# A change to a kernel

A Trainium2 kernel in raw Bass. Each change is traced through the code before it is run; then its result is given, and at the end why.

## The inputs

From the reference program:

~~~python
D_MODEL = 1024
BATCH = 1
SEQ = 512
DEPTH = 1
MIX_WIDTH = D_MODEL
DA_HEADS = 4
DA_QK_DIM = 64
DA_V_DIM = 2 * DA_QK_DIM
DA_WIDTH = DA_HEADS * DA_V_DIM
RET_HEADS = 4
RET_QK_DIM = 64
RET_V_DIM = 2 * RET_QK_DIM
RET_WIDTH = RET_HEADS * RET_V_DIM
Q_BLOCK = 128
RET_CHUNK = 128
EPS = 1e-6
DA_Q_COLS = DA_HEADS * 2 * DA_QK_DIM
DA_K_COLS = DA_HEADS * 2 * DA_QK_DIM
DA_V_COLS = DA_WIDTH
DA_G_COLS = DA_WIDTH
RET_Q_COLS = RET_HEADS * RET_QK_DIM
RET_K_COLS = RET_HEADS * RET_QK_DIM
RET_V_COLS = RET_WIDTH
RET_G_COLS = RET_WIDTH
IN_WIDTH = DA_Q_COLS + DA_K_COLS + DA_V_COLS + DA_G_COLS + RET_Q_COLS + RET_K_COLS + RET_V_COLS + RET_G_COLS
CONV_WIDTH = D_MODEL
CONV_K = 3
N_Q_HEADS = 16
N_KV_HEADS = 4
HEAD_DIM = 64
ATTN_WIDTH = N_Q_HEADS * HEAD_DIM
KV_WIDTH = N_KV_HEADS * HEAD_DIM
WINDOW = 128
BLOCK = 128
N_BRANCHES = 2
NEG_INF = -1e30
IN_COLS = sum(IN_SIZES)
SPLIT_POINTS = tuple(int(c) for c in np.cumsum(IN_SIZES)[:-1])
_drawn_inputs = setup_inputs
def setup_inputs(seed=0):
    out = dict(first_inputs(seed))
    for name, value in second_inputs(seed + 1).items():
        if name != "x":
            out[name + "_2"] = value
    return out
def setup_inputs(seed=0):
    import zlib
    import numpy as np
    out = dict(_drawn_inputs(seed))
    spreads = {}
    factors = {'norm_w': 3.102,
     'q_norm_w': 8.0,
     'k_norm_w': 8.0,
     'lambda_q1': 64.0,
     'lambda_q2': 3.71,
     'lambda_k2': 5.695,
     'subln_w': 8.0,
     'q_norm_g_2': 39.417,
     'k_norm_g_2': 33.595,
     'sinks_2': 64.0,
     'gate_b_2': 64.0,
     'norm_g_2': 3.589}
    for name, (base, spread) in spreads.items():
        noise = np.random.default_rng([zlib.crc32(name.encode()), seed]).standard_normal(out[name].shape)
        drawn = base * np.exp(spread * noise) if base else spread * noise
        out[name] = __import__('jax').numpy.asarray(drawn.astype(out[name].dtype))
    for name, factor in factors.items():
        out[name] = (out[name] * factor).astype(out[name].dtype)
    return out
~~~

## The kernel

This version passes the check below. Parts that the changes do not touch are left out, as marked.

~~~python
from contextlib import ExitStack
import concourse.bass as bass
from concourse import mybir
F32 = mybir.dt.float32
F32R = mybir.dt.float32r
I32 = mybir.dt.int32
ALU = mybir.AluOpType
ACT = mybir.ActivationFunctionType
AXX = mybir.AxisListType.X
P = 128
S = 512
ST = S // P
D = 1024
KC = D // P
EPS = 1e-6
# ... lines 16 to 18 left out
DA_HEADS = 4
# ... lines 20 to 91 left out
            (TRA, [("w_in", 1536 + P * j) for j in range(4)]), (TRA, [("w_in", 3072 + P * j) for j in range(4)]),
            (NAT, [("w_out", 0)]), (NAT, [("w_out", 512)]),
            (NAT, [("w_in_2", K2)]), (NAT, [("w_in_2", Q2)]), (NAT, [("w_in_2", Q2 + 512)]),
            (TRA, [("w_in_2", Z2 + P * j) for j in range(4)]),
            (TRA, [("w_in_2", Z2 + 512 + P * j) for j in range(4)])][u]
    if u < U_COUT:
        t = u - U_CONV
        return TRA, [("w_in_2", c + P * t) for c in (CV, CC, CB, CZ)]
    return TRA, [("w_conv_out_2", P * (4 * (u - U_COUT) + j)) for j in range(4)]
UNIT = [unit_columns(u) for u in range(UNITS)]
NATURAL_BEFORE = [sum(UNIT[v][0] == NAT for v in range(u)) for u in range(UNITS)]
# ... lines 103 to 109 stand in the diff
SO_SUM_AT = (AOUT - 4, AOUT - 3, AOUT - 3, AOUT - 2)
SO_HI_AT = ((AOUT - 1, 0), (AOUT - 1, 1), (AOUT, 0), (AOUT, 1))
SO_LOW_AT = ((AOUT, 0), (AOUT, 1), (AOUT + 1, 1), (AOUT + 2, 1))
XS_HOOKS = (7, 7, 8, 9)
XD_HOOKS = (10, 11, 12, 13, 14, 15, 16, 18)
TURNS = [("KT", U_Q, 0, 3), ("QT", U_V, 0, 4), ("KT2", U_Q20, 0, 3), ("QT2", U_Q21, 0, 3), ("QT2", U_Z0, 4, 4)]
def steps_after(n, half):
    out = []
    i = 2 * n + half
    if i == 0:
        out.append(("XT", 2))
    if 0 <= i < 5:
# ... lines 122 to 141 left out
    for kind, unit, first, later in TURNS:
        j = 2 * (n - 4 * unit) + half - later
        if 0 <= j < 4:
            out.append((kind, first + j))
    i = 2 * (n - 4 * U_KV) + half
    out += [("XS", s) for s in range(ST) if XS_HOOKS[s] == i]
    if i in XD_HOOKS:
        out.append(("XD", XD_HOOKS.index(i)))
    if (n, half) == (4 * U_RQK + 1, 0):
        out.append(("DECAYS", 0))
# ... lines 152 to 157 stand in the diff
        out.append(("TW", g - 2))
    if 0 <= g < DA_STEPS:
        out.append(("S", g))
    if 1 <= g < DA_STEPS + 1:
        out.append(("W", g - 1))
    if 3 <= g < DA_STEPS + 3 and g % ST == (ST - 1 + 3) % ST:
        out.append(("AN", (g - 3) // ST))
# ... lines 165 to 173 stand in the diff
            out += [("KV", h), ("RS", h)]
        if 1 <= h < RET_HEADS + 1:
            out.append(("RA", h - 1))
    finals = {21: 0, 22: 1, 23: 2, 25: 3, 27: 4, 29: 5, 32: 6, 34: 7}
    if g in finals:
        out.append(("F", finals[g]))
    if g - 1 in finals:
        out.append(("FL", finals[g - 1]))
    if g in RET_NORMS:
        out.append(("RB", RET_NORMS.index(g)))
# ... lines 184 to 219 left out
def build(nc, a):
    with ExitStack() as ctx:
        def sb(name, shape, dt=F32, stack=ctx):
            return stack.enter_context(nc.sbuf_tensor(name, shape, dt))
        def sem(name):
            return ctx.enter_context(nc.semaphore(name))
# ... lines 226 to 250 left out
        rs_v = sb("rs_v", [P, 32]); rs_y = sb("rs_y", [P, 32]); rs_t = sb("rs_t", [P, 32])
# ... lines 252 to 263 left out
        one = ExitStack()
        scoring = ExitStack()
        q_stack = sb("q_stack", [P, 2 * DA_HEADS, S], F32R, stack=scoring)
        scoring.close()
        rk_own = sb("rk_own", [P, RET_HEADS, S], stack=one)
        q_decT = sb("q_decT", [P, RET_HEADS, S], stack=one)
# ... lines 270 to 272 left out
        va = sb("va", [P, ST, 512], stack=one)
        rqk = sb("rqk", [P, ST, 512], stack=one)
        prob = sb("prob", [P, 2, 2, S], stack=one)
# ... lines 276 to 278 left out
        rqT = sb("rqT", [P, 2, S], stack=one)
        sq = sb("sq", [P, S], stack=one)
        th = sb("th", [P, S], stack=one)
        rs_row_1 = sb("rs_row_1", [P, S], stack=one)
        o_raw = sb("o_raw", [P, 4, ST, P], stack=one)
        vr = sb("vr", [P, ST, 512], stack=one)
        gT = sb("gT", [P, KC, S], stack=one)
        mix_hi = sb("mix_hi", [P, KC, S], F32R, stack=one)
        mix_lo = sb("mix_lo", [P, KC, S], F32R, stack=one)
        k_hi2, k_lo2 = mix_hi, mix_lo
        table = sb("table", [P, 2, TAB], stack=one)
        diff = sb("diff", [P, TAB], stack=one)
        k_decay = sb("k_decay", [P, ST, RET_HEADS, 2, HD], stack=one)
        dmat = sb("dmat", [P, RET_HEADS, P], stack=one)
        decays = sb("decays", [P, 2, RET_HEADS, P], stack=one)
        lam_s = sb("lam_s", [P, 2], stack=one); lam_e = sb("lam_e", [P, 2], stack=one); neg_lam = sb("neg_lam", [P, 1], stack=one)
        first_use = sb("first_use", [P, 1], stack=one)
        lam_j = sb("lam_j", [P, HD], stack=one)
# ... lines 297 to 302 stand in the diff
        rec = sb("rec", [P, 8, 2], stack=one); lam_rec = sb("lam_rec", [P, 2, 1], stack=one)
        one.close()
        stage = prob[:].rearrange("p a b s -> p (a b) s")
        two = ExitStack()
        x1 = sb("x1", [P, ST, D], stack=two)
        gating = ExitStack()
        gT2 = sb("gT2", [P, KC, S], stack=gating)
        gating.close()
        part = sb("part", [P, KC, S], stack=two)
        convolved = ExitStack()
        yc_hi = sb("yc_hi", [P, KC, S], F32R, stack=convolved)
# ... lines 314 to 434 left out
        def halves(c):
            return (slice(0, HD), slice(HD, P))[::1 - 2 * c]
# ... lines 437 to 469 left out
        dec_abs = sem("dec_abs"); dec_exp = sem("dec_exp")
        lam_sum = sem("lam_sum"); lam_exp = sem("lam_exp")
        weights_ready = sem("weights_ready")
        sq_done = sem("sq_done"); sq_used = sem("sq_used")
        heads_done = sem("heads_done")
        qk_hi_done = sem("qk_hi_done")
        qk2_hi_done = sem("qk2_hi_done")
        t_done = sem("t_done"); t_free = sem("t_free")
        scores_done = sem("scores_done"); score_read = sem("score_read")
        neg_max = sem("neg_max"); exp_done = sem("exp_done"); weight_done = sem("weight_done")
# ... lines 480 to 486 stand in the diff
        th_done = sem("th_done"); mix_hi_done = sem("mix_hi_done"); mixed = sem("mixed")
        scores2 = sem("scores2"); score2_copied = sem("score2_copied"); score2_read = sem("score2_read"); neg_max2 = sem("neg_max2")
        exp2_done = sem("exp2_done"); weight2_done = sem("weight2_done")
        rec2_done = sem("rec2_done")
        v2_hi_done = sem("v2_hi_done"); pT_done = sem("pT_done"); pT_hi_done = sem("pT_hi_done"); pT_split = sem("pT_split")
        av2_done = sem("av2_done")
        o2_low = sem("o2_low")
        o2_summed = sem("o2_summed")
        o2_gated = sem("o2_gated")
        o2_split = sem("o2_split"); yc_done = sem("yc_done"); merged = sem("merged")
        cv_zero = sem("cv_zero")
        act_chain = sem("act_chain"); dve_chain = sem("dve_chain"); pool_chain = sem("pool_chain")
# ... lines 499 to 537 left out
        def _(sp):
# ... lines 539 to 559 left out
            for i in range(1, 4):
                cols_i = slice(256 * i, 256 * i + 256)
# ... lines 562 to 579 left out
            def load_x_again(i):
                if i == 0:
                    sp.wait_ge(av_done, DA_STEPS + RET_HEADS)
                h, pair = divmod(i, 2)
                tiles, columns = slice(2 * pair, 2 * pair + 2), slice(512 * h, 512 * h + 512)
                sp.dma_start(x1[:, tiles, columns],
                             a["x"][0, 256 * pair:256 * pair + 256, columns].rearrange("(t p) d -> p t d", p=P)).then_inc(x_again[h], 16)
# ... lines 587 to 603 left out
                    t = 2 * row + s
                    sp.dma_start(a["out"][0, t * P:(t + 1) * P, col * 512:(col + 1) * 512],
                                 x1[:, t, col * 512:(col + 1) * 512]).then_inc(out_written, 16)
            sp.wait_ge(out_written, 16 * 2 * ST)
        @block.gpsimd
        def _(pool):
            pool.memset(ident[:], 0.0).then_inc(pool_chain, 1)
            pool.wait_ge(pool_chain, 1)
            pool.affine_select(out=ident[:], in_=ident[:], compare_op=ALU.not_equal, fill=1.0, base=0,
                               pattern=[[-1, P]], channel_multiplier=1).then_inc(setup, 1)
            pool.iota(table[:, 0, :].bitcast(I32), pattern=[[1, TAB]], base=-CENTRE, channel_multiplier=-1).then_inc(setup, 1)
# ... lines 615 to 624 stand in the diff
                raw, hi, _ = ring(n)
# ... lines 626 to 631 stand in the diff
                    blocks = blocks[:1]
                pool.wait_ge(pT_hi_done, m + 1)
                if m:
                    pool.wait_ge(av2_done, m)
                for c, (op, base, pattern, step) in enumerate(blocks):
                    pool.affine_select(out=pT_hi[:, c, :, :], in_=pT[:, 0, :, :], compare_op=op, fill=0.0,
                                       base=base, pattern=pattern, channel_multiplier=step)
                pool.wait_ge(pT_done, m + 1)
                for c, (op, base, pattern, step) in enumerate(blocks):
                    last = pool.affine_select(out=pT_lo[:, c, :, :], in_=pT[:, 1, :, :], compare_op=op, fill=0.0,
# ... lines 642 to 673 left out
            pool.wait_ge(raw_landed[0], 16)
            pool.tensor_scalar(w_hi[:, 0, 512:D], w_raw[:, 0, 512:D], 1.0, 1.0, ALU.mult, ALU.mult).then_inc(hi_done, 1)
            for n in range(1, SLOTS - 1):
                round_piece(n)
            for n in range(GATES):
                for half in range(2):
                    if half == 1:
                        for m in ROUNDED_AT.get(n, ()):
                            if not AOUT <= m < COUT:
                                round_piece(m)
# ... lines 684 to 689 stand in the diff
                    if SO_SUM_AT[i] == n:
                        attended_sum(i)
                if n in SUM_AT:
                    gather(SUM_AT.index(n))
            for m in ROUNDED_AT[GATES]:
                round_piece(m)
            for n in LOW_BY_DMA:
                gather_low(n)
        @block.scalar
        def _(act):
# ... lines 700 to 702 left out
            def done(ins):
                chain[0] += 1
                ins.then_inc(act_chain, 1)
                act.wait_ge(act_chain, chain[0])
            def take_xt(m):
# ... lines 708 to 711 left out
                act.activation(x_raw[b][0][:, c, :], xt_banks[c % 4], ACT.Copy, scale=norm_cols[:, m:m + 1]).then_inc(xt_hi_done, 1)
# ... lines 713 to 718 left out
            act.activation(first_use[:], ident[:, 0:1], ACT.Copy)
# ... lines 720 to 728 left out
            def distance_table(h):
                act.activation(table[:, h % 2, :], diff[:], ACT.Abs, scale=2.0 ** (-8.0 * (h + 1) / DA_HEADS)).then_inc(distance_done, 1)
            def round_out(n):
                raw, hi, _ = ring(n)
                act.wait_ge(raw_landed[slot_of(n)], 16 * landings(n))
                wait_room(act, n)
                act.activation(hi, raw, ACT.Copy).then_inc(out_hi_done, 1)
            def round_block(n):
                raw, hi, _ = ring(n)
                act.wait_ge(raw_landed[slot_of(n)], 16 * landings(n))
                wait_room(act, n)
                act.activation(hi, raw, ACT.Copy).then_inc(block_hi_done, 1)
                if n in LOW_BY_DMA:
                    act.wait_ge(block_hi_done, n - ROUNDED_BY_ACT + 1)
                    act.activation(ring(n)[2], hi.bitcast(F32), ACT.Copy, scale=-1.0).then_inc(minus_done, 1)
            def take_first(c):
# ... lines 745 to 748 left out
                act.activation(u_sum, gate_banks[7 * c % 8], ACT.Copy).then_inc(u_copied, 1)
            def take_first_out(pair):
# ... lines 751 to 754 left out
                act.activation(u_sum, out_bank(7 * pair), ACT.Copy).then_inc(out_first, 1)
            def take_tanh(c, r):
                act.wait_ge(combined, 7 * c + COMBINED[(S4, A22)[r]])
                for h in range(2):
                    for g in range(2):
                        t = KC * g + c + 4 * h
                        x = logit[:, r, h, g, :]
                        last = act.activation(x, x, ACT.Tanh, bias=half_b[:, t:t + 1], scale=0.5 - h)
                last.then_inc(logits_done, 1)
            def round_merged(c, r):
                act.wait_ge(gated, 6 * c + 3 * r + 3)
                act.activation(pair_of(m_hi, c, r)[:, r:2, :], pair_of(part, c, r)[:, r:2, :], ACT.Copy).then_inc(m_hi_done, 1)
            def gate_step(x):
# ... lines 768 to 784 left out
                if PRODUCTS + 1 <= x < PRODUCTS + 3:
                    for k in (2 * (x - PRODUCTS - 1), 2 * (x - PRODUCTS - 1) + 1):
                        act.wait_ge(s_summed, k + 1)
                        for t in (k, k + 4):
                            act.activation(s_hi[:, t, :], part[:, t, :], ACT.Copy).then_inc(s_hi_done, 1)
            last_tanh = ()
            def take_low(m):
# ... lines 792 to 794 left out
                for odd in range(2):
                    act.activation(o2_sum[odd * HD:(odd + 1) * HD, :, :], o2_heads(slice(HD, P), odd), ACT.Copy).then_inc(o2_low, 1)
            def take_retention(m):
                act.wait_ge(rt_done, m + 1)
                if m == 0:
                    act.wait_ge(halves_set, 4)
                if m == 2:
                    act.wait_ge(av_done, DA_STEPS)
                if m < 2:
                    for c in range(2):
                        last = act.activation(rk_own[:, 2 * m + c, :], score[:, m % 2, :], ACT.Copy, scale=half_of[:, c:c + 1])
                else:
                    last = act.activation(rqT[:, m - 2, :], score[:, m % 2, :], ACT.Copy)
                last.then_inc(rt_free, 1)
            for n in range(PIECES):
                for half in range(2):
                    for kind, m in STEPS[(n, half)]:
                        if kind == "RT":
                            take_retention(m)
                    for u, j in tiles_done(n, half):
# ... lines 815 to 818 left out
                        if u in (U_K, U_Q):
# ... lines 820 to 824 left out
                            act.activation(stage[:, j, :], b, ACT.Copy, scale=rs_x[:, 0, j:j + 1]).then_inc(evacuated[j], 1)
                        elif u == U_V:
                            act.wait_ge(t_done, T_USE[("KT", 3)] + 1)
                            act.activation(va[:, j, :], b, ACT.Copy, scale=rs_x[:, 0, j:j + 1]).then_inc(evacuated[j], 1)
                        elif u == U_RQK:
                            act.wait_ge(t_done, T_USE[("KT", 3)] + 1)
                            act.activation(rqk[:, j, 0:256], b[:, 0:256], ACT.Copy, scale=rs_x[:, 0, j:j + 1])
                            act.activation(rqk[:, j, 256:512], b[:, 256:512], ACT.Copy, scale=rs_k[:, j:j + 1]).then_inc(evacuated[j], 1)
                        elif u == U_RV:
                            act.activation(vr[:, j, :], b, ACT.Copy, scale=rs_x[:, 0, j:j + 1]).then_inc(evacuated[j], 1)
                        elif u in (U_GA, U_GR):
# ... lines 836 to 839 left out
                            act.activation(th[:], gT[:, g, :], ACT.Tanh, scale=0.5).then_inc(th_done, 1)
                        elif u in (U_O0, U_O1):
# ... lines 842 to 845 left out
                            act.activation(sq[:], x1[:, j, h * 512:(h + 1) * 512], ACT.Square,
                                           accum_out=ssq_half[:, j, h:h + 1]).then_inc(ssq_done, 1)
                        elif u == U_KV:
                            act.wait_ge(rs_done, 2)
                            done(act.activation(stage2[:, j, 0:256], b[:, 0:256], ACT.Copy, scale=rs_x[:, 1, j:j + 1]))
                            act.activation(v2[:, j, :, 0, :],
                                                b[:, 256:512].rearrange("p (h d) -> p h d", h=KV_HEADS),
                                                ACT.Copy, scale=rs_x[:, 1, j:j + 1]).then_inc(v2_hi_done, 1)
                            square(sq2[:, 0:256], stage2[:, j, 0:256])
                        elif u in (U_Q20, U_Q21):
# ... lines 856 to 858 left out
                            act.activation(held[:, j, :], b, ACT.Copy, scale=rs_x[:, 1, j:j + 1]).then_inc(evacuated[j], 1)
                            wait_evacuated(act, u, j)
                            square(sq2[:], held[:, j, :])
                        elif U_CONV <= u < U_COUT and j == 0:
                            if u > U_CONV:
                                wait_evacuated(act, u - 1, 1)
                            act.activation(vt[:], b, ACT.Copy).then_inc(evacuated[0], 1)
                        else:
                            if u >= U_COUT:
                                t = 4 * (u - U_COUT) + j
                                act.wait_ge(out_combined, OUT_PIECES)
                                act.activation(part[:, t, :], b, ACT.Copy, scale=0.5).then_inc(evacuated[j], 1)
# ... lines 871 to 876 left out
                            act.activation(th2[:], b, ACT.Tanh, scale=0.5).then_inc(th_done, 1)
                    if n == FINAL + 2 * A11 + 1:
                        wait_block(act, A11, half)
                        act.wait_ge(combined, 7 * PAIRS)
                        act.activation((th2, acc)[half][:], block_banks[0][half], ACT.Copy).then_inc(p1_copied, 1)
                    if n >= GATES and half == 1:
                        gate_step(n - GATES)
                    if (n, half) in SO_HI_AT:
                        product, after_sums = ((S2, 3), (S1, 1), (S4, 4), (S3, 2))[SO_HI_AT.index((n, half))]
                        act.wait_ge(so_summed, after_sums)
                        act.activation(sum_of_attended(product)[0], raw_sum(product), ACT.Copy).then_inc(so_hi_done, 1)
# ... lines 888 to 892 left out
                    if half == 1 and COUT + 2 <= n < COUT + 6:
                        q = n - COUT - 2
                        act.wait_ge(sx_summed, (4, 6, 8, 10)[q])
                        act.activation(quarter(sx_hi, *SX_AT[q]), quarter(sx, *SX_AT[q]), ACT.Copy).then_inc(sx_hi_done, 1)
                    if (n, half) in ((4 * U_K + 3, 1), (4 * U_Q + 3, 1)):
                        for j in range(ST):
                            wait_evacuated(act, n // 4, j)
                            square((sq, th)[j % 2][:], stage[:, j, :], 2)
                    for kind, m in STEPS[(n, half)]:
# ... lines 902 to 906 left out
                        elif kind == "RS_ROW":
                            act.wait_ge(rs_turned, m + 1)
                            act.activation(rs_row_1[:], bank_o[:], ACT.Copy).then_inc(rs_row_done, 1)
                        elif kind == "XS":
                            act.wait_ge(rs_done, 2)
                            act.activation(xs[:, :, m * P:(m + 1) * P], x1[:, m, :].rearrange("p (k d) -> p k d", k=KC),
                                           ACT.Copy, scale=rs_x[:, 1, m:m + 1]).then_inc(xs_done, 1)
                        elif kind == "XD":
                            act.wait_ge(xd_done, m + 1)
                            act.activation(xt_hi[:, m, :], xd_banks[m % 3], ACT.Copy, scale=norm_cols[:, KC + m:KC + m + 1]).then_inc(xd_hi_done, 1)
                        elif kind == "PARAMS":
                            act.wait_ge(dec_abs, 1)
                            act.activation(dec_e[:], dec_a[:], ACT.Exp, scale=-1.0).then_inc(dec_exp, 1)
                            act.wait_ge(lam_sum, 1)
                            act.activation(lam_e[:], lam_s[:], ACT.Exp).then_inc(lam_exp, 1)
                        elif kind == "KT":
# ... lines 923 to 925 left out
                            for mp in range(2):
                                here, there = halves(mp)
                                for r in (here, there):
                                    last = act.activation(k_hi2[r, 2 * m + mp, :], turn_banks[m % 2][here, :], ACT.Copy, scale=kw[here, :])
                                last.then_inc(qk_hi_done, 1)
                        elif kind == "QT":
                            act.wait_ge(t_done, T_USE[(kind, m)] + 1)
                            for mp in range(2):
                                here, _ = halves(mp)
                                act.activation(q_stack[here, 2 * m + mp, :], bank_t[here, :], ACT.Copy, scale=qws[here, :]).then_inc(qk_hi_done, 1)
                        elif kind == "TW":
# ... lines 937 to 939 left out
                            act.activation(wT[:, m % 2, :], bank_t[:], ACT.Copy).then_inc(t_free, 1)
                        elif kind == "S":
# ... lines 942 to 946 left out
                            if m % ST == 0 and ST <= m < DA_STEPS - ST:
                                distance_table(m // ST + 1)
                        elif kind == "RA" or kind == "AV" and m % ST == ST - 1:
                            h = m // ST if kind == "AV" else DA_HEADS + m
                            act.wait_ge(av_done, m + 1 if kind == "AV" else DA_STEPS + m + 1)
                            if h >= 4:
                                act.wait_ge(t_done, T_USE[("F", h - 4)] + 1)
                            o = o_raw[:, h % 4, :, :].rearrange("p i v -> p (i v)")
                            if kind == "AV":
                                for i in range(ST):
                                    last = act.activation(o_raw[:, h, i, :], bank_o[:, i * P:(i + 1) * P], ACT.Copy,
                                                          scale=rec[:, (m - m % ST + i) % 8, 0:1])
                                last.then_inc(o_free, 1)
                            else:
# ... lines 961 to 966 stand in the diff
                        elif kind == "KT2":
                            act.wait_ge(t_done, T_USE[(kind, m)] + 1)
                            act.activation(k2_hi[:, m, :], bank_t[:], ACT.Copy, scale=k2w).then_inc(qk2_hi_done, 1)
                        elif kind == "QT2":
                            act.wait_ge(t_done, T_USE[(kind, m)] + 1)
                            for c in range(2):
                                here, _ = halves(c)
                                act.activation(q2(2 * m + c)[here, :, :], bank_t[here, :].rearrange("p (s q) -> p s q", s=ST),
                                               ACT.Copy, scale=q2ws[here, :]).then_inc(qk2_hi_done, 1)
                        elif kind == "S2":
                            if m >= KV_HEADS:
                                act.wait_ge(scores2, m + 1)
                                act.wait_ge(t_done, T_USE[("TP", m - 2)] + 1)
                                act.activation(own_scores(prob2[:, m % 2, :, 0:P]), two_keys(1), ACT.Copy).then_inc(score2_copied, 1)
# ... lines 981 to 987 left out
                        elif kind == "W2":
                            act.wait_ge(rec2_done, m + 1)
                            for r in range(GROUP):
                                last = act.activation(prob2[:, m % 2, r, 0:P], prob2[:, m % 2, r, 0:P], ACT.Copy, scale=rec2[:, m % 4, r:r + 1])
# ... lines 992 to 994 left out
                        elif kind == "OS":
                            act.wait_ge(o2_gated, WIN_STEPS)
                            tokens = slice(0, 256 if m < 4 else S)
                            act.activation(o2_hi[:, m, tokens], gT2[:, m, tokens], ACT.Copy).then_inc(o2_hi_done, 1)
                        elif kind == "TP":
# ... lines 1000 to 1002 left out
                            act.activation(pT[:, 0, :, :], bank_t[:].rearrange("p (r x) -> p r x", r=GROUP), ACT.Copy).then_inc(pT_hi_done, 1)
# ... lines 1004 to 1009 left out
                        act.wait_ge(decay_arg, 1)
                        act.activation(ret_c[:], ret_c[:], ACT.Exp).then_inc(decay_done, 1)
                    if (n, half) == (4 * U_RQK + 2 + RET_HEADS, 0):
                        act.wait_ge(decay_arg, 1 + RET_HEADS)
                        act.activation(dmat[:], dmat[:], ACT.Exp).then_inc(decay_done, 1)
                        act.activation(decays[:], decays[:], ACT.Exp).then_inc(decay_done, 1)
        @block.vector
        def _(dve):
            chain = [0]
            def done(ins):
# ... lines 1020 to 1034 stand in the diff
                dve.scalar_tensor_tensor(out=x_raw[b][1][:, c, :], in0=xt_banks[c % 4], scalar=norm_cols[:, m:m + 1],
                                         in1=x_raw[b][0][:, c, :].bitcast(F32), op0=ALU.mult, op1=ALU.subtract).then_inc(xt_split, 1)
            def split_piece(n):
                if AOUT <= n < COUT:
                    dve.wait_ge(out_hi_done, n - AOUT + 1)
                elif n < ROUNDED_BY_ACT:
                    dve.wait_ge(hi_done, n + 1 - (OUT_PIECES if n >= COUT else 0))
                else:
                    dve.wait_ge(block_hi_done, n - ROUNDED_BY_ACT + 1)
                raw, hi, lo = ring(n)
                dve.tensor_tensor(lo, raw, hi.bitcast(F32), ALU.subtract).then_inc(w_split, 1)
            dve.memset(sq[:], 0.0).then_inc(warm_ready, 1)
# ... lines 1047 to 1089 left out
            def prepare_decays():
                dve.wait_ge(diff_done, 1)
                minus_p = diff[:, CENTRE:CENTRE + 1]
                for c in range(2):
                    here, there = halves(c)
                    dve.memset(half_of[here, c:c + 1], 1.0).then_inc(halves_set, 1)
                    dve.memset(half_of[there, c:c + 1], 0.0).then_inc(halves_set, 1)
# ... lines 1097 to 1114 left out
            def head_sums(dst, buf, heads):
                sums[0] += 1
                dve.wait_ge(sq_done, sums[0])
                dve.tensor_reduce(dst, buf.rearrange("p (h d) -> p h d", h=heads), AXX, ALU.add).then_inc(sq_used, 1)
# ... lines 1119 to 1122 left out
            def take_tiles(n, half):
                for u, j in tiles_done(n, half):
                    b = bank(u, j)
                    if u in (U_K, U_Q, U_KV, U_Q20, U_Q21):
                        heads = 4 if u == U_KV else 8
                        st, buf = (stage, sq) if u < U_KV else (stage3 if u == U_Q21 else stage2, sq2)
# ... lines 1129 to 1133 left out
                        for i in {0: (), 1: (), 2: (0, 1, 2), 3: (3,)}[j] if u in (U_K, U_Q) else (j,):
                            src = th if u in (U_K, U_Q) and i % 2 else buf
                            head_sums(rs_v[:, heads * i:heads * i + heads], src[:, 0:heads * HD], heads)
                        if j == 3:
                            dve.wait_ge(sq_used, sums[0])
                            rsqrt(4 * heads, HD)
                            for s in range(ST):
                                y = rs_y[:, heads * s:heads * s + heads]
                                src = st[:, s, 0:heads * HD].rearrange("p (h d) -> p h d", h=heads)
                                if u == U_K:
                                    dve.tensor_tensor(k_heads[:, s, :].rearrange("p (h d) -> p h d", h=heads), src,
                                                      y.unsqueeze(2).broadcast_to([P, heads, HD]), ALU.mult).then_inc(heads_done, 1)
                                elif u == U_KV:
                                    dst = k_dup[:, s, :]
                                    dve.tensor_tensor(
                                        dst.rearrange("p (h c d) -> p h c d", h=heads, c=2),
                                        src.unsqueeze(2).broadcast_to([P, heads, 2, HD]),
                                        y.unsqueeze(2).unsqueeze(3).broadcast_to([P, heads, 2, HD]), ALU.mult).then_inc(heads_done, 1)
                                else:
                                    dve.tensor_tensor(src, src, y.unsqueeze(2).broadcast_to([P, heads, HD]),
# ... lines 1154 to 1229 left out
            def input_sums(q):
                x = [[[quarter(t, row, col).bitcast(F32) for t in (xt_hi, xt_lo)] for col in range(2)] for row in range(2)]
                s1, s2, s4, s3 = (quarter(sx, *at) for at in SX_AT)
                def add(out, one, other, op):
                    dve.tensor_tensor(out, one, other, op).then_inc(sx_summed, 1)
                    sx_count[0] += 1
                    dve.wait_ge(sx_summed, sx_count[0])
                def minus(out, one, other):
                    dve.scalar_tensor_tensor(out=out, in0=one, scalar=-1.0, in1=other, op0=ALU.mult, op1=ALU.subtract).then_inc(sx_summed, 1)
# ... lines 1239 to 1300 left out
            def gate_step(x):
                c, i = divmod(x, 7)
                ended = c - 1 if 0 < c <= PAIRS else None
                if i == 0 and ended is not None:
# ... lines 1305 to 1307 left out
                if i == 1 and ended is not None:
                    merged_low(ended, 1)
                if i == 2 and ended is not None:
# ... lines 1311 to 1332 left out
            def add_blocks(product, s):
# ... lines 1334 to 1339 left out
                def add(i, out, one, other, op=ALU.add):
                    if added(product, s, i) > 1:
                        dve.wait_ge(x_added, added(product, s, i) - 1)
                    dve.tensor_tensor(out, one, other, op).then_inc(x_added, 1)
# ... lines 1344 to 1363 left out
            def take_steps(n, half):
                for kind, m in STEPS[(n, half)]:
                    if kind == "XT":
                        take_xt_low(m)
                    elif kind == "RS_X":
                        dve.wait_ge(ssq_done, ST + 2 * ST * m)
                        if m == 0:
                            done(dve.tensor_copy(rs_v[:, 0:ST], ssq[:]))
                        else:
                            done(dve.tensor_tensor(rs_v[:, 0:ST], ssq_half[:, :, 0], ssq_half[:, :, 1], ALU.add))
                        rsqrt(ST, D)
                        if m == 0:
                            dve.tensor_scalar(rs_k[:], rs_y[:, 0:ST], QK_SCALE, None, ALU.mult)
                        dve.tensor_copy(rs_x[:, m, :], rs_y[:, 0:ST]).then_inc(rs_done, 1)
                        if m == 0:
                            dve.memset(ones, 1.0)
                            dve.tensor_tensor(diag.rearrange("p (s r) -> p s r", s=ST), ident[:].unsqueeze(1).broadcast_to([P, ST, P]),
                                              rs_y[:, 0:ST].unsqueeze(2).broadcast_to([P, ST, P]), ALU.mult).then_inc(diag_done, 1)
# ... lines 1382 to 1392 left out
                    elif kind in ("KT", "QT"):
                        for mp in range(2):
                            here, there = halves(mp)
                            dve.wait_ge(qk_hi_done, 2 * T_USE[(kind, m)] + mp + 1)
                            dst, high, scale = (k_lo2, k_hi2, kw) if kind == "KT" else (q_stack, q_stack, qws)
                            b = turn_banks[m % 2 if kind == "KT" else 0]
                            for r in ((here, there) if kind == "KT" else (there,)):
                                low = dve.scalar_tensor_tensor(out=dst[r, 2 * m + mp, :], in0=b[here, :], scalar=scale[here, :],
# ... lines 1401 to 1443 left out
                        dve.scalar_tensor_tensor(out=prob[:, sl, 0, :], in0=prob[:, sl, 1, :], scalar=lam_rec[:, sl, 0:1],
                                                 in1=prob[:, sl, 0, :], op0=ALU.mult, op1=ALU.add).then_inc(weight_done, 1)
                    elif kind == "RN":
                        dve.wait_ge(decay_done, 1)
                        if m == 0:
                            for j in range(ST):
                                wait_evacuated(dve, U_RQK, j)
                        dve.tensor_tensor(k_decay[:, :, :, m, :], rqk[:, :, 256:512].rearrange("p s (h d) -> p s h d", h=RET_HEADS),
                                          ret_c[:, m, :].unsqueeze(1).unsqueeze(3).broadcast_to([P, ST, RET_HEADS, HD]),
                                          ALU.mult).then_inc(ret_scaled, 1)
# ... lines 1454 to 1460 stand in the diff
                                last = dve.tensor_tensor(q_decT[d * HD:(d + 1) * HD, h, :].rearrange("p (s q) -> p s q", s=ST),
                                                         score[here, m % 2, :].rearrange("p (s q) -> p s q", s=ST),
                                                         decays[here, d, h, :].unsqueeze(1).broadcast_to([HD, ST, P]), ALU.mult)
                        last.then_inc(q_decayed, 1)
                    elif kind == "KV":
                        kv, state = ([t[:, c * P:(c + 1) * P] for c in range(ST)] for t in (score[:, 0, :], prob[:, m % 2, 1, :]))
                        f, b = slice(0, HD), slice(HD, P)
                        dve.wait_ge(kr_done, 2 * m + 1)
                        if m < 2:
                            dve.wait_ge(weight_done, DA_STEPS)
                        else:
                            dve.wait_ge(av_done, DA_STEPS + m - 1)
# ... lines 1473 to 1484 left out
                    elif kind == "RS":
                        dve.wait_ge(kr_done, 2 * m + 2)
                        if m == 0:
                            dve.wait_ge(decay_done, 2)
                        if m < 2:
                            dve.wait_ge(t_done, T_USE[("TW", DA_STEPS - 1)] + 1)
                        dve.tensor_tensor(prob[:, m % 2, 0, :].rearrange("p (c q) -> p c q", c=ST), score[:, 1, :].rearrange("p (c q) -> p c q", c=ST),
                                          dmat[:, m, :].unsqueeze(1).broadcast_to([P, ST, P]), ALU.mult).then_inc(kr_free, 1)
                    elif kind == "AN":
                        h = m
# ... lines 1495 to 1512 stand in the diff
                        dve.scalar_tensor_tensor(out=gT[:, m, :], in0=bank_t[:], scalar=sub_s[:, 0:1] if m < DA_HEADS else 0.5,
                                                 in1=gT[:, m, :], op0=ALU.mult, op1=ALU.mult).then_inc(t_free, 1)
                    elif kind == "FL":
                        dve.wait_ge(mix_hi_done, m + 1)
                        dve.tensor_tensor(mix_lo[:, m, :], gT[:, m, :], mix_hi[:, m, :].bitcast(F32), ALU.subtract).then_inc(mixed, 1)
                    elif kind == "S2":
                        i, j = divmod(m, KV_HEADS)
                        if m == 0:
                            dve.wait_ge(setup_mask, 1)
                        dve.wait_ge(scores2, m + 1)
# ... lines 1523 to 1531 left out
                        else:
                            dve.wait_ge(score2_copied, m - KV_HEADS + 1)
                            for b in range(2):
                                last = dve.copy_predicated(prob2[:, m % 2, b::2, 0:P],
                                                           mask[:, P:2 * P].bitcast(I32).unsqueeze(1).broadcast_to([P, 2, P]),
# ... lines 1537 to 1554 left out
                    elif kind == "AG":
# ... lines 1556 to 1558 left out
                        for odd in range(2):
                            r = slice(odd * HD, (odd + 1) * HD)
                            dve.wait_ge(o2_low, 2 * m + odd + 1)
                            dve.tensor_tensor(o2_sum[r, :, :], o2_heads(slice(0, HD), odd), o2_sum[r, :, :], ALU.add).then_inc(o2_summed, 1)
# ... lines 1563 to 1565 left out
                    elif kind == "OS":
                        dve.wait_ge(o2_gated, WIN_STEPS)
                        dve.wait_ge(o2_hi_done, m + 1)
                        tokens = slice(0, 256 if m < 4 else S)
# ... lines 1570 to 1615 left out
        def _(pe):
# ... lines 1617 to 1638 left out
            def step(kind, m):
# ... lines 1640 to 1703 left out
                elif kind == "RT":
                    if m < 2:
                        pe.wait_ge(score_read, 2 * DA_STEPS)
                    else:
                        pe.wait_ge(rt_free, m - 1)
                    if m == 0:
                        for j in range(ST):
                            wait_evacuated(pe, U_RQK, j)
                    for s in range(ST):
                        if m < 2:
                            src = rqk[:, s, 256 + m * P:256 + (m + 1) * P]
                        else:
                            src = rqk[:, s, (m - 2) * P:(m - 1) * P]
                        last = pe.transpose(score[:, m % 2, s * P:(s + 1) * P], src, ident[:])
                    last.then_inc(rt_done, 1)
# ... lines 1719 to 1725 stand in the diff
                    else:
                        pe.wait_ge(kr_free, 2 * m - 1)
                    for c in range(ST):
                        last = pe.matmul(score[:, 0, c * P:(c + 1) * P], k_decay[:, c, m, :, :].rearrange("p c d -> p (c d)"),
                                         vr[:, c, m * P:(m + 1) * P], start=True, stop=True)
                    last.then_inc(kr_done, 1)
# ... lines 1732 to 1737 stand in the diff
                    last.then_inc(kr_done, 1)
                elif kind == "RA":
                    pe.wait_ge(kr_free, 2 * m + 2)
                    pe.wait_ge(o_free, DA_HEADS + m)
                    for c in range(ST):
                        tile = slice(c * P, (c + 1) * P)
                        pe.matmul(bank_o[:, tile], prob[:, m % 2, 0, tile], vr[:, c, m * P:(m + 1) * P], start=True, stop=False)
                        last = pe.matmul(bank_o[:, tile], q_decT[:, m, tile], prob[:, m % 2, 1, tile], start=False, stop=True)
                    last.then_inc(av_done, 1)
                elif kind == "F":
                    pe.wait_ge(o_normed, m + 1)
                    transposes((kind, m), [o_raw[:, m % 4, i, :] for i in range(ST)], quarters(bank_t))
# ... lines 1750 to 1756 left out
                elif kind == "S2":
                    i, j = divmod(m, KV_HEADS)
                    keys = slice(max(i - 1, 0) * P, (i + 1) * P)
                    width = P if i == 0 else 2 * P
# ... lines 1761 to 1764 left out
                    for r in range(GROUP):
                        dst = score[:, r % 2, (r // 2) * 256:(r // 2) * 256 + width]
# ... lines 1767 to 1772 left out
                elif kind == "AV2":
                    i, j = divmod(m, KV_HEADS)
                    pe.wait_ge(pT_split, m + 1)
                    if m == 0:
                        for s in range(ST):
                            wait_evacuated(pe, U_KV, s)
                        pe.wait_ge(o_free, DA_HEADS + RET_HEADS)
# ... lines 1780 to 1787 left out
            def keep_busy(count):
                for _ in range(count):
                    pe.matmul(bank(U_K, 3)[:, 0:256], sq[:, 0:P], sq[:, 0:256], start=True, stop=True)
# ... lines 1791 to 1966 left out
~~~

## The check

Each version is built for the chip and then run in the instruction-level simulator with its race detector on. The run must end, and the outputs must be finite and agree with the reference within bounds. A version can fail by a data race, a semaphore race, a deadlock, NaN or inf, wrong values, a read of memory that it has not written, or a refusal by the build. The simulator fills memory that was never written with NaN and refuses most reads of bytes that still belong to an earlier tile.

## Change 1, to the kernel above

~~~diff
--- before.py
+++ after.py
@@ -103,7 +103,7 @@
 DA_STEPS = DA_HEADS * ST
 WIN_STEPS = ST * KV_HEADS
 DA_FIRST = 4 * U_RQK
-RET_FIRST = DA_STEPS + 4
+RET_FIRST = DA_STEPS + 5
 RET_NORMS = (RET_FIRST + 3, RET_FIRST + 5, RET_FIRST + 9, RET_FIRST + 11)
 WIN_FIRST = 4 * U_Z0 + 5
 X_AGAIN_AT = range(4 * U_O0 + 3, 4 * U_O0 + 7)
@@ -152,6 +152,9 @@
     if half == 0 and 4 * U_RQK + 2 <= n < 4 * U_RQK + 2 + RET_HEADS:
         out.append(("DMAT", n - 4 * U_RQK - 2))
     g = 2 * (n - DA_FIRST) + half
+    x = 2 * (g - DA_STEPS - 1)
+    if 0 <= x < 4:
+        out += [("RT", x), ("RT", x + 1)]
     if 3 <= g < DA_STEPS + 3:
         out.append(("AV", g - 3))
     if 2 <= g < DA_STEPS + 2:
@@ -165,9 +168,6 @@
     out += [("ON", h) for h in range(DA_HEADS) if g == DA_STEPS + 3 + h // 2]
     if g in (10, 11):
         out.append(("RN", g - 10))
-    x = 2 * (g - DA_STEPS - 1)
-    if 0 <= x < 4:
-        out += [("RT", x), ("RT", x + 1)]
     h, odd = divmod(g - RET_FIRST, 2)
     if not odd:
         if 0 <= h < RET_HEADS:
@@ -297,6 +297,7 @@
         dec = sb("dec", [P, 8], stack=one); dec_a = sb("dec_a", [P, 8], stack=one); dec_e = sb("dec_e", [P, 8], stack=one)
         dec_z = sb("dec_z", [P, 8], stack=one); dec_q = sb("dec_q", [P, 8], stack=one); dec_p = sb("dec_p", [P, 8], stack=one)
         log_g = sb("log_g", [P, 8], stack=one); steps_to = sb("steps_to", [P, 2], stack=one); half_of = sb("half_of", [P, 2], stack=one)
+        rs_o = sb("rs_o", [P, 2 * DA_STEPS], stack=one); ret_mean = sb("ret_mean", [P, DA_STEPS], stack=one); minus_half = sb("minus_half", [P, ST], stack=one)
         ret_c = sb("ret_c", [P, 4, RET_HEADS], stack=one); rs_k = sb("rs_k", [P, ST], stack=one)
         neg_log_b = sb("neg_log_b", [P, 4], stack=one)
         mx = sb("mx", [P, 2, 2], stack=one); neg_mx = sb("neg_mx", [P, 2, 2], stack=one); den = sb("den", [P, 2, 2], stack=one)
@@ -480,7 +481,7 @@
         av_done = sem("av_done"); o_free = sem("o_free"); o_normed = sem("o_normed")
         diff_done = sem("diff_done"); distance_done = sem("distance_done")
         decay_arg = sem("decay_arg"); decay_done = sem("decay_done")
-        ret_scaled = sem("ret_scaled"); q_decayed = sem("q_decayed"); halves_set = sem("halves_set")
+        ret_scaled = sem("ret_scaled"); q_decayed = sem("q_decayed"); o_root = sem("o_root"); o_mean = sem("o_mean"); halves_set = sem("halves_set")
         rt_done = sem("rt_done"); rt_free = sem("rt_free")
         kr_done = sem("kr_done"); kr_free = sem("kr_free")
         gates_done = sem("gates_done")
@@ -615,10 +616,10 @@
             def prepare_mask():
                 pool.wait_ge(piece_done, 4 * U_KV)
                 pool.memset(mask[:], 0.0).then_inc(pool_chain, 1)
-                pool.wait_ge(pool_chain, 2)
+                pool.wait_ge(pool_chain, 3)
                 pool.affine_select(out=mask[:], in_=mask[:], compare_op=ALU.is_ge, fill=BIG, base=P,
                                    pattern=[[-1, 2 * P]], channel_multiplier=1).then_inc(pool_chain, 1)
-                pool.wait_ge(pool_chain, 3)
+                pool.wait_ge(pool_chain, 4)
                 pool.affine_select(out=mask[:], in_=mask[:], compare_op=ALU.is_ge, fill=BIG, base=-1,
                                    pattern=[[1, 2 * P]], channel_multiplier=-1).then_inc(setup_mask, 1)
             def round_piece(n):
@@ -626,6 +627,13 @@
                 pool.wait_ge(raw_landed[slot_of(n)], 16 * landings(n))
                 wait_room(pool, n)
                 pool.tensor_scalar(hi, raw, 1.0, 1.0, ALU.mult, ALU.mult).then_inc(hi_done, 1)
+            def retention_root(m):
+                columns = slice(ST * m, ST * m + ST)
+                if m == 0:
+                    pool.memset(minus_half[:], -0.5).then_inc(pool_chain, 1)
+                    pool.wait_ge(pool_chain, 2)
+                pool.wait_ge(o_mean, m + 1)
+                pool.tensor_tensor(rs_o[:, DA_STEPS + ST * m:DA_STEPS + ST * m + ST], ret_mean[:, columns], minus_half[:], ALU.pow).then_inc(o_root, 1)
             def part_keys(m):
                 blocks = [(ALU.is_ge, 0, [[0, GROUP], [1, P]], -1), (ALU.is_ge, -1, [[0, GROUP], [-1, P]], 1)]
                 if m < KV_HEADS:
@@ -684,6 +692,8 @@
                     for kind, m in STEPS[(n, half)]:
                         if kind == "TP":
                             part_keys(m)
+                        elif kind == "RB":
+                            retention_root(m)
                 if n == 4 * U_Q20:
                     prepare_mask()
                 for i in range(4):
@@ -961,6 +971,13 @@
                                 act.activation(o, bank_o[:], ACT.Copy).then_inc(o_free, 1)
                             act.wait_ge(o_free, h + 1)
                             square(sq[:], o)
+                        elif kind in ("ON", "RB"):
+                            h = m if kind == "ON" else DA_HEADS + m
+                            act.wait_ge(o_root, 1 if kind == "ON" else m + 2)
+                            for i in range(ST):
+                                o = o_raw[:, h % 4, i, :]
+                                last = act.activation(o, o, ACT.Copy, scale=rs_o[:, ST * h + i:ST * h + i + 1])
+                            last.then_inc(o_normed, 1)
                         elif kind == "F":
                             act.wait_ge(t_free, T_USE[(kind, m)] + 1)
                             act.activation(mix_hi[:, m, :], gT[:, m, :], ACT.Copy).then_inc(mix_hi_done, 1)
@@ -1020,15 +1037,18 @@
                 chain[0] += 1
                 ins.then_inc(dve_chain, 1)
                 dve.wait_ge(dve_chain, chain[0])
-            def rsqrt(n, width):
+            def rsqrt(n, width, out=None, ready=None):
                 v, y, t = rs_v[:, 0:n], rs_y[:, 0:n], rs_t[:, 0:n]
                 done(dve.tensor_scalar(v, v, 1.0 / width, EPS, ALU.mult, ALU.add))
                 done(dve.tensor_scalar(t.bitcast(I32), v.bitcast(I32), 1, None, ALU.logical_shift_right))
                 done(dve.tensor_scalar(y.bitcast(I32), t.bitcast(I32), -1.0, float(RSQRT_SEED), ALU.mult, ALU.add))
-                for _ in range(3):
+                for i in range(3):
                     done(dve.scalar_tensor_tensor(out=t, in0=y, scalar=-0.5, in1=y, op0=ALU.mult, op1=ALU.mult))
                     done(dve.tensor_tensor(t, t, v, ALU.mult))
-                    done(dve.scalar_tensor_tensor(out=y, in0=t, scalar=1.5, in1=y, op0=ALU.add, op1=ALU.mult))
+                    if i == 2 and ready is not None:
+                        dve.scalar_tensor_tensor(out=out, in0=t, scalar=1.5, in1=y, op0=ALU.add, op1=ALU.mult).then_inc(ready, 1)
+                    else:
+                        done(dve.scalar_tensor_tensor(out=y, in0=t, scalar=1.5, in1=y, op0=ALU.add, op1=ALU.mult))
             def take_xt_low(m):
                 b, c = divmod(m, KC)
                 dve.wait_ge(xt_hi_done, m + 1)
@@ -1454,7 +1474,7 @@
                     elif kind == "RT" and m >= 2:
                         if m == 2:
                             dve.wait_ge(decay_done, 3)
-                        dve.wait_ge(rt_done, m + 1)
+                        dve.wait_ge(rt_free, m + 1)
                         for c in range(2):
                             here, h = slice(c * HD, (c + 1) * HD), 2 * (m - 2) + c
                             for d in range(2):
@@ -1495,18 +1515,12 @@
                         head_sums(rs_v[:, ST * h:ST * h + ST], sq[:], ST)
                         if h == DA_HEADS - 1:
                             dve.wait_ge(sq_used, sums[0])
-                            rsqrt(DA_STEPS, P)
-                    elif kind == "ON":
-                        o = o_raw[:, m, :, :]
-                        dve.tensor_tensor(o, o, rs_y[:, ST * m:ST * m + ST].unsqueeze(2).broadcast_to([P, ST, P]), ALU.mult).then_inc(o_normed, 1)
+                            rsqrt(DA_STEPS, P, rs_o[:, 0:DA_STEPS], o_root)
                     elif kind == "RB":
-                        h = m
-                        head_sums(rs_v[:, 0:ST], sq[:], ST)
+                        mean = ret_mean[:, ST * m:ST * m + ST]
+                        head_sums(mean, sq[:], ST)
                         dve.wait_ge(sq_used, sums[0])
-                        dve.wait_ge(o_normed, DA_HEADS + h)
-                        rsqrt(ST, P)
-                        o = o_raw[:, h, :, :]
-                        dve.tensor_tensor(o, o, rs_y[:, 0:ST].unsqueeze(2).broadcast_to([P, ST, P]), ALU.mult).then_inc(o_normed, 1)
+                        dve.tensor_scalar(mean, mean, 1.0 / P, EPS, ALU.mult, ALU.add).then_inc(o_mean, 1)
                     elif kind == "F":
                         dve.wait_ge(t_done, T_USE[(kind, m)] + 1)
                         dve.wait_ge(gates_done, m + 1)
@@ -1719,7 +1733,7 @@
                 elif kind == "KV":
                     if m == 0:
                         pe.wait_ge(rt_free, 4)
-                        pe.wait_ge(q_decayed, 2)
+                        pe.wait_ge(q_decayed, 1)
                         pe.wait_ge(ret_scaled, 2)
                         for j in range(ST):
                             wait_evacuated(pe, U_RV, j)
@@ -1732,6 +1746,8 @@
                 elif kind == "RS":
                     if m:
                         pe.wait_ge(kr_free, 2 * m)
+                    else:
+                        pe.wait_ge(q_decayed, 2)
                     for c in range(ST):
                         last = pe.matmul(score[:, 1, c * P:(c + 1) * P], rk_own[:, m, c * P:(c + 1) * P],
                                          rqT[:, m // 2, c * P:(c + 1) * P], start=True, stop=True)
~~~

### Trace

1. Hunks, in order.
- `RET_FIRST` goes from `DA_STEPS + 4` to `DA_STEPS + 5`. `RET_NORMS` moves with it. `finals` is not in the diff.
- The RT steps move to the front of the per-`g` list.
- New tiles: `rs_o` [P,32], `ret_mean` [P,16], `minus_half` [P,4].
- New semaphores: `o_root`, `o_mean`.
- The `pool_chain` waits in `prepare_mask` rise from 2, 3 to 3, 4.
- `retention_root` is new on GpSimd: a memset, then a `pow` into `rs_o`. It is called on RB.
- ON and RB scaling of `o_raw` moves to ScalarE, which now increments `o_normed`.
- `rsqrt` gains `out` and `ready`.
- The VectorE RT step waits `rt_free` in place of `rt_done`.
- VectorE AN sends its root to `rs_o`. VectorE RB only forms the mean.
- PE KV waits `q_decayed` 1; RS with m=0 waits 2.

2. Schedule numbers. `DA_STEPS` = 16, so `RET_FIRST` = 21 (was 20).
- KV and RS fall at g = 21, 23, 25, 27.
- RA(0..3) falls at g = 23, 25, 27, 29 (was 22, 24, 26, 28).
- RB(0..3) falls at g = 24, 26, 30, 32 (was 23, 25, 29, 31).
- F falls at 21, 22, 23, 25, 27, 29, 32, 34, as before.
- FL falls one later: 22, 23, 24, 26, 28, 30, 33, 35.
- Append order inside one g is RT, AV, ..., KV, RS, RA, F, FL, RB.

3. `pool_chain`. The ident memset gives 1, the `minus_half` memset 2, the mask memset 3, the first mask select 4. RB(0) is at n = 4·U_RQK + 12. `prepare_mask` runs at n = 4·U_Q20, which comes after the out-projection units. The printed waits therefore match the order of increments.

4. RT and the score banks. RT(2) uses `score[:, 0]`, RT(3) uses `score[:, 1]`. ScalarE reads each, increments `rt_free`, and VectorE then reads after `dve.wait_ge(rt_free, m + 1)`, so the two never read one bank together. Does KV(0) overwrite bank 0 too soon? It waits `rt_free` 4 and `q_decayed` 1, the latter being RT(2)'s increment. Bank 1 may still be under VectorE's RT(3) read, but KV writes bank 0 only. RS(0) writes bank 1 after `pe.wait_ge(q_decayed, 2)`. Both banks are covered. RA reads `q_decT` only after RS has been through VectorE.

5. The new data path. `head_sums(mean, ...)` increments `sq_used`; VectorE waits for it before rescaling `mean` in place and incrementing `o_mean`. GpSimd waits `o_mean` m+1 and, at m=0, `pool_chain` 2 before it reads `minus_half`. It writes `rs_o[:, 16+4m : 20+4m]`. ScalarE reads `rs_o[:, ST * h + i]` with h = 4+m, the same columns, after `o_root` m+2. `o_root` 1 comes from the VectorE AN root, and RB(0)'s mean follows that root in VectorE's order with its inputs. For ON, columns 0..15 are written by `out=`, with `o_root` 1 following. Writer and reader agree. Whether GpSimd accepts `pow` in `tensor_tensor` the Trainium skill does not say; the operands are SBUF and fp32.

6. `o_raw` and F. ScalarE scales `o_raw[:, h % 4]` in place after `act.wait_ge(o_free, h + 1)` earlier in its own stream, and PE F waits `o_normed` m+1. ScalarE emits ON(0..3) then RB(0..3), so counts 1..8 fall in order. F(4) at 27 follows RB(0) at 24; F(5) at 29 follows RB(1) at 26; F(6) at 32 follows RB(2) at 30; F(7) at 34 follows RB(3) at 32. These waits look backwards.

7. The single `sq` buffer. RA ends with `square(sq[:], o)` on ScalarE. The body of `square` is left out. Every retention head uses the same `sq`, though, so RA(k+1)'s square has to wait until RB(k)'s `head_sums` has read it and incremented `sq_used`; the alternating `(sq, th)` calls pass 2, the plain calls use the default. What must VectorE pass before each of these increments?
- RA(1), g=25, needs RB(0), g=24. VectorE first passes FL(2) at 24, which needs ScalarE's F(2) at 23. That is behind ScalarE already.
- RA(2), g=27, needs RB(1), g=26. FL(3) at 26 needs F(3) on ScalarE at 25. Also behind.
- RA(3), g=29, needs RB(2), g=30. Here the consumer sits in a later step than the producer that waits on it, so the steps between need following.

8. RA(3) by hand. At g=29 the list holds RA(3), then F(5), since `finals[29]` is 5. ScalarE takes RA(3): `av_done` is reachable, F(3) at 25 is past, the copy runs, `o_free` 8 arrives, then the square waits for RB(2)'s `sq_used`. ScalarE's F(5), which does `mix_hi_done`, is behind it in the same queue.
VectorE at g=29 runs F(5): `t_done` for F(5) needs `o_normed` 6, which ScalarE gave at RB(1), so it passes and increments `t_free`. At g=30 VectorE's list has FL(5), then RB(2). FL(5) does `dve.wait_ge(mix_hi_done, m + 1)`, that is 6. The sixth increment is ScalarE's F(5), which stands behind RA(3). RB(2)'s `head_sums` stands behind FL(5).
So ScalarE waits for VectorE's RB(2), VectorE waits for ScalarE's F(5), and each stands behind the other's blocked instruction. The waits sit in per-engine in-order streams.

9. Was that cycle present before? With `RET_FIRST` 20, RA(3) was at 28 and RB(2) at 29. VectorE passed FL(4) at 28, needing ScalarE's F(4) at 27, and F(5) at 29, needing `t_done` from PE. Neither needed ScalarE beyond RA(3). FL(5) at 30 came after RB(2). Moving RB(2) to 30 while `finals` stays puts FL(5) in front of it. The shift by one creates the cycle.

10. Could unprinted code open it? Lines 184 to 219 are left out, as is `square`. A reordering there cannot be seen; the printed loops all walk `STEPS[(n, half)]` in order. If `square` did not wait, RA(3) would overwrite `sq` before RB(2) reads it.

11. Space grows by 208 bytes per partition, a small amount. `rsqrt` with `ready` leaves `rs_y` unwritten on its last pass, and AN's readers now use `rs_o`.

12. Weighing. The ScalarE/VectorE cycle at RA(3), RB(2), F(5), FL(5) does not depend on timing, so it should be met on every schedule. The `pow` operand on GpSimd is the lesser doubt, as a build refusal. Forecast: the kernel hangs around g = 29 to 30.

Verdict before the run: it deadlocks (chance of passing: 10 in 100).

### Result

The version deadlocked.

~~~text
DeadlockException: Deadlock detected!
simulate(): machine quiescent with 24 timeline(s) still parked — deadlock:
  core 0 I-1329: parked on SemWait { wait: SyncWait { sync_type: semaphore, id: 156, ant_name: Some("sq_used"), wait_mode: sem_ge_imm, wait_value: Some(15), wait_reg: None }, receive_overhead_ns: 8 }
  core 0 I-155: parked on SemWait { wait: SyncWait { sync_type: semaphore, id: 130, ant_name: Some("piece_done"), wait_mode: sem_ge_imm, wait_value: Some(29), wait_reg: None }, receive_overhead_ns: 0 }
  core 0 I-2919: parked on SemWait { wait: SyncWait { sync_type: semaphore, id: 185, ant_name: Some("mix_hi_done"), wait_mode: sem_ge_imm, wait_value: Some(6), wait_reg: None }, receive_overhead_ns: 7 }
[cut]
~~~

## Trying a fix

Step 8 found this fault. I-1329 wants `sq_used` 15, which RB(2) gives as the fifteenth `head_sums`, and I-2919 is FL(5) wanting `mix_hi_done` 6. The message is cut. A repair must put RB(2) ahead of FL(5); their append order alone does so, leaving both shifts of g alone.

~~~diff
--- before.py
+++ after.py
@@ -178,8 +178,8 @@
     if g in finals:
         out.append(("F", finals[g]))
+    if g in RET_NORMS:
+        out.append(("RB", RET_NORMS.index(g)))
     if g - 1 in finals:
         out.append(("FL", finals[g - 1]))
-    if g in RET_NORMS:
-        out.append(("RB", RET_NORMS.index(g)))
     k, phase = divmod(2 * (n - WIN_FIRST) + half, 3)
     if phase == 0:
~~~

VectorE had already reached FL(5), so at g=30 it can take RB(2) instead, whose square comes from RA(2). Its `sq_used` 15 frees RA(3), then ScalarE's F(5) gives `mix_hi_done` 6. At g=24 and 26 the swap only needs squares issued earlier, and no count or space changes. The remaining risk is a fault behind the deadlock, such as a race around GpSimd's root or the shifted tiles. Passing is more likely than not. Chance of passing: 73 in 100.

The patched version passed the check.

The run confirms that RB(2) ahead of FL(5) ends the hang and that no second fault which the check can find stood behind it; the patched version was not run on a chip. The patch cures the fault. "A repair must put RB(2) ahead of FL(5)" is too strong: F(5) ahead of RA(3) in the lists also opens the cycle. FL(2), FL(3) and FL(5) now stand behind an RB, an order needed only for FL(5).

## Why change 1 failed

Two in-order engines each wait for something queued behind the other's blocked instruction.

In the earlier passing kernel RA(3) was at 28, RB(2) at 29 and FL(5) at 30, so the order was safe; `finals` did not move with `RET_FIRST`.

The rule comes from the code's waits, with the Trainium skill's PSUM page, which gives ScalarE and VectorE strict FIFO queues. A chip would hang too.

The trace in hindsight. The forecast of a deadlock was right. Step 8 decided it, and step 9 is right that the shift put FL(5) ahead of RB(2). Steps 7 and 8 rested on the left-out body of `square`; the wait on `sq_used` confirms what was inferred. Step 10's doubt about unprinted reordering is settled by the two waits in the message. Step 12's lesser doubt, `pow` in GpSimd's `tensor_tensor`, is settled for build and simulator, since the patched version keeps it; on a chip, not run.

To carry over. When a change shifts one group of steps in a static schedule shared by in-order engines, while a table such as `finals` stays, list each engine's order around every single-buffer handover and check that the waits form no ring in which each awaited increment stands behind another engine's wait of the same ring.
